# A change to a kernel

A Trainium2 kernel in raw Bass. Each change is traced through the code before it is run; then its result is given, and at the end why.

## The inputs

From the reference program:

~~~python
D_MODEL = 1024
BATCH = 1
SEQ = 1024
DEPTH = 1
CHUNK = 64
Q_BLOCK = 128
PLE_DIM = 256
D_FF = 4 * D_MODEL
EPS = 1e-6
GLA_HEADS = 4
GLA_DK = D_MODEL // 16
GLA_DV = D_MODEL // 8
GLA_GATE_RANK = 16
GLA_TAU = 16.0
GLA_WIDTH = GLA_HEADS * GLA_DV
MLA_HEADS = 8
MLA_NOPE = 64
MLA_ROPE = 32
MLA_V = 64
MLA_QK = MLA_NOPE + MLA_ROPE
MLA_Q_RANK = 256
MLA_KV_RANK = 128
MLA_WIDTH = MLA_HEADS * MLA_V
ROPE_THETA = 10000.0
D_MIX = GLA_WIDTH + MLA_WIDTH
IN_SPLITS = (GLA_HEADS * GLA_DK, GLA_HEADS * GLA_DK, GLA_WIDTH, GLA_GATE_RANK,
             GLA_WIDTH, MLA_Q_RANK, MLA_KV_RANK, MLA_ROPE)
D_IN = (GLA_HEADS * GLA_DK * 2 + GLA_WIDTH * 2 + GLA_GATE_RANK
        + MLA_Q_RANK + MLA_KV_RANK + MLA_ROPE)
POOL_WINDOWS = (2, 4, 8, 16)
N_POOL_GROUPS = len(POOL_WINDOWS)
POOL_WIDTH = D_MODEL // 2
POOL_GC = POOL_WIDTH // N_POOL_GROUPS
HEAD_DIM = 64
N_Q_HEADS = (D_MODEL // 2) // HEAD_DIM
N_KV_HEADS = 2
GROUP = N_Q_HEADS // N_KV_HEADS
WINDOW = 128
BLOCK = 128
def setup_inputs(seed=0):
    out = dict(first_inputs(seed))
    for name, value in second_inputs(seed + 1).items():
        if name != "x":
            out[name + "_2"] = value
    return out
def setup_inputs(seed=0):
    import zlib
    import numpy as np
    out = dict(_drawn_inputs(seed))
    spreads = {}
    factors = {'gla_gate_b': 2.89,
     'mla_q_norm': 6.879,
     'mla_kv_norm': 3.632,
     'qk_norm_q': 6.492,
     'qk_norm_k': 6.408,
     'ple_norm': 14.731,
     'b_ple_gate': 14.937,
     'b_in_2': 4.556,
     'attn_sinks_2': 8.0,
     'gla_gate_w2': 3.274,
     'gla_out_norm': 3.25}
    for name, (base, spread) in spreads.items():
        noise = np.random.default_rng([zlib.crc32(name.encode()), seed]).standard_normal(out[name].shape)
        drawn = base * np.exp(spread * noise) if base else spread * noise
        out[name] = __import__('jax').numpy.asarray(drawn.astype(out[name].dtype))
    for name, factor in factors.items():
        out[name] = (out[name] * factor).astype(out[name].dtype)
    return out
~~~

## The kernel

This version passes the check below. Parts that the changes do not touch are left out, as marked.

~~~python
import math
from contextlib import ExitStack
import concourse.bass as bass
import numpy as np
from concourse import mybir
F32 = mybir.dt.float32
F32R = mybir.dt.float32r
I32 = mybir.dt.int32
ACT = mybir.ActivationFunctionType
ALU = mybir.AluOpType
AX_X = mybir.AxisListType.X
P = 128
S = 1024
D = 1024
DT = D // P
HALF = 512
# ... lines 17 to 19 left out
GH, GDK, GDV, GRANK = 4, 64, 128, 16
NCH = S // CHUNK
MH, NOPE, ROPE, QKD = 8, 64, 32, 96
LEVELS = [32, 16, 8, 4, 2, 1]
PIECES = [(qt, c0, min((qt + 1) * P - c0, HALF)) for qt in range(WIN) for c0 in range(0, (qt + 1) * P, HALF)]
PIECES_T = [(half, kt, max(half * HALF, kt * P), (half + 1) * HALF - max(half * HALF, kt * P))
            for half in range(2) for kt in range(4 * half + 4)]
HD, NQ, NKV = 64, 8, 2
POOL_W = (2, 4, 8, 16)
NEG = -1e30
B_PP, B_WIN, B_WOUT, B_MLP1 = 0, 2, 18, 26
B_GATE, B_WIN2, B_MRG, B_WO2, B_MLP2, B_END = 90, 98, 108, 132, 140, 204
O_PP, O_WIN, O_WOUT, O_UP1, O_H1, O_GATE, O_WIN2, O_Y, O_WO2, O_UP2, O_H2 = (
    0, 2, 10, 18, 26, 58, 66, 74, 82, 90, 98)
C_ATTN, C_MLP, C_PLE, C_BPLE, C_MIXPRE, C_MIXPOST, C_MLPPRE, C_MLPPOST = range(0, 64, 8)
C_BIN, C_POOLS, C_GATEB, C_GOUT, C_QN, C_KVN, C_QKQ, C_QKK, C_SINK = 64, 90, 94, 96, 97, 99, 100, 101, 102
NCOL = 110
def build(nc, t):
    ctx = ExitStack()
    with ctx:
        base = (nc.sbuf_base + 31) // 32 * 32
        nc.bump_sbuf(int(207.75 * 1024) + base - nc.sbuf_base)
        def at(name, shape, kb, dt=F32):
            return nc.alloc_sbuf_tensor_at(name, shape, dt, offset=base + int(kb * 1024))
        def sem(name):
            return ctx.enter_context(nc.semaphore(name))
        XB, PB, QB_, WB, TB, RB, CB = 0, 32, 96, 160, 184, 192, 204
        X = at("X", [P, DT, S], XB)
        opP_hi, opP_lo = at("opP_hi", [P, DT, S], PB, F32R), at("opP_lo", [P, DT, S], PB + 32, F32R)
        opQ_hi, opQ_lo = at("opQ_hi", [P, DT, S], QB_, F32R), at("opQ_lo", [P, DT, S], QB_ + 32, F32R)
# ... lines 50 to 56 left out
        ident = at("ident", [P, P], CB + 0.5)
        col = at("col", [P, NCOL], CB + 1)
        small = at("small", [P, 64], CB + 1.5)
# ... lines 60 to 63 left out
        Z = at("Z", [P, 16, S], QB_)
        VT = at("VT", [P, WIN, 512], XB)
        Bc, E = at("Bc", [P, 2, S], XB + 16), at("E", [P, 2, S], XB + 24)
        KE = [at("KE0", [P, 2, S], TB), at("KE1", [P, 2, S], QB_ + 32)]
# ... lines 68 to 75 left out
        QX = at("QX", [P, 2, S], PB + 40)
        SQG = at("SQG", [P, 2, S], PB + 48)
        decay = small[:, 8:40]
        head_root = [KE[h // 2][:, h % 2, :] for h in range(GH)]
        head_gate = [E[:, 0, :], E[:, 1, :], Bc[:, 0, :], Bc[:, 1, :]]
        LSQ = at("LSQ", [P, 3, S], XB)
        LRT = at("LRT", [P, 2, S], XB + 16)
        QK = at("QK", [P, 2, 2, S], XB)
        SQ = at("SQ", [P, 2, S], XB + 16)
        SW = at("SW", [P, 2, S], XB + 24)
        RR = at("RR", [P, 2, S], PB)
        CT, SN = at("CT", [P, S], PB + 8), at("SN", [P, S], PB + 12)
        PT = at("PT", [P, 4, HALF], PB + 32)
        VA = at("VA", [P, 2, WIN, P], PB + 40)
# ... lines 90 to 105 stand in the diff
        O2 = at("O2", [P, 512], QB_ + 61)
        S2 = at("S2", [P, NQ, 256], QB_)
        P2 = at("P2", [P, NQ, 256], QB_ + 8)
        PT2 = at("PT2", [P, NQ, 2, P], QB_ + 40)
        kb2 = at("kb2", [P, 2, 256], QB_ + 48)
        mask2 = at("mask2", [P, 2, 256], QB_ + 50)
        qb2 = at("qb2", [P, 2, 4, P], RB + 8)
        wpool = at("wpool", [P, 4, P], RB + 4)
        icnt = at("icnt", [P, 4, 16], CB + 1.75)
        m8, e8, d8, r8 = (small[:, 48 + 0:56], small[:, 56:64], small[:, 8:16], small[:, 16:24])
        nm8 = small[:, 24:32]
        Xre = at("Xre", [P, DT, S], PB + 32)
        ps = ctx.enter_context(nc.psum_tensor("ps", [P, 8, HALF], F32))
        def banks(a, n):
            return ps[:, a:a + n, :].rearrange("p a b -> p (a b)")
# ... lines 121 to 123 left out
        operand_hi, operand_ready = sem("operand_hi"), sem("operand_ready")
        sq_done, ssq_done, stat_done, r_done = sem("sq_done"), sem("ssq_done"), sem("stat_done"), sem("r_done")
        x_landed = [sem(f"x_landed{k}") for k in range(DT)]
        x_back = [sem("x_back0"), sem("x_back1")]
        p_landed, cst_landed, ones_set = sem("p_landed"), sem("cst_landed"), sem("ones_set")
        pp_mm, pp_evac, pp_spilled = sem("pp_mm"), sem("pp_evac"), sem("pp_spilled")
        act_step, dve_step, pool_step = sem("act_step"), sem("dve_step"), sem("pool_step")
        relu_sq = sem("relu_sq")
        pp_back, gated, pp_used, x_upd = sem("pp_back"), sem("gated"), sem("pp_used"), sem("x_upd")
        y_stored = sem("y_stored")
        g = {n: sem("gla_" + n) for n in (
# ... lines 135 to 145 stand in the diff
        class Link:
            def __init__(self, eng, steps):
                self.eng, self.steps, self.n = eng, steps, 0
            def __call__(self, ins):
                ins.then_inc(self.steps, 1)
                self.n += 1
                self.eng.wait_ge(self.steps, self.n)
        def tile(ap, n):
            return ap[:, n, :] if isinstance(n, int) else ap[:, bass.ds(n, 1), :].rearrange("p a b -> p (a b)")
        def stream(eng, b0, n, body, n0=0):
            with eng.Fori(0, n // 2) as i:
                for j in range(2):
                    body(i * 2 + (b0 + j), i + b0 // 2, i * 2 + (n0 + j), j)
        block = ctx.enter_context(nc.Block())
        @block.sync
        def _(sp):
# ... lines 162 to 169 left out
            def head_weights(h, slot):
                if not isinstance(h, int) or h >= 2:
                    sp.wait_ge(m["job"], h * 12 - 20)
                sp.dma_start(wq_h[:, slot, :], t["w_uq"][bass.ds(h * P, P), :]).then_inc(m[f"w{slot}"], 16)
                sp.dma_start(wk_h[:, slot, :], t["w_uk"][bass.ds(h * P, P), :]).then_inc(m[f"w{slot}"], 16)
            def swap(h, slot):
                sp.wait_ge(m["nrm"], h * 2 + 2)
                if not isinstance(h, int) or h >= 1:
                    sp.wait_ge(m["rope"], h)
                sp.dma_start(SW[64:80, :, :], QK[80:96, slot, :, :]).then_inc(m["swap"], 16)
                sp.dma_start(SW[80:96, :, :], QK[64:80, slot, :, :]).then_inc(m["swap"], 16)
# ... lines 181 to 202 left out
        def _(pool):
            link = Link(pool, pool_step)
            pool.dma_start(col[:, :], t["cols"]).then_inc(cst_landed, 16)
            pool.dma_start(ident[:, :], t["ident"]).then_inc(cst_landed, 16)
            pool.dma_start(p_f[:, :, :], t["pT"].rearrange("(k p) n -> p k n", p=P)).then_inc(p_landed, 16)
            for k in range(DT):
# ... lines 209 to 216 left out
            pool.dma_start(gw2[0:GRANK, :], t["gw2"]).then_inc(g["w2"], 16)
            pool.dma_start(lmask[:, :, :], t["lmask"]).then_inc(g["consts"], 16)
            pool.dma_start(dmask[:, :], t["dmask"]).then_inc(g["consts"], 16)
            pool.wait_ge(stat_done, 1)
            link(pool.memset(reset[:, :], 1.0))
# ... lines 222 to 233 stand in the diff
            pool.wait_ge(m["consts"], 2)
            pool.memset(VA[:, 1, :, 0:64], 1.0).then_inc(m["consts"], 1)
            pool.wait_ge(m["consts"], 3)
# ... lines 237 to 243 stand in the diff
                    .then_inc(m["swn"], 1)
            pool.wait_ge(pp_spilled, 16)
            pool.wait_ge(operand_ready, O_H1 + 32)
            pool.dma_start(T[:, 1, :], t["pp_spill"][0:P, :]).then_inc(pp_back, 16)
            with pool.Fori(1, DT) as i:
# ... lines 249 to 251 left out
            pool.wait_ge(x_upd, DT)
            pool.dma_start(t["x_spill"].rearrange("(k p) n -> p k n", p=P), X[:, :, :]).then_inc(s["spill"], 16)
            pool.wait_ge(mm_done, B_WIN2)
            pool.dma_start(tabC[:, :], t["tabC"]).then_inc(s["consts"], 16)
            pool.dma_start(tabS[:, :], t["tabS"]).then_inc(s["consts"], 16)
# ... lines 257 to 275 stand in the diff
            for k in range(DT):
                pool.dma_start(Xre[:, k, :], t["x_spill"][k * P:(k + 1) * P, :]).then_inc(x_landed[k], 16)
            pool.wait_ge(s["mt"], DT)
            pool.dma_start(t["x_spill"].rearrange("(k p) n -> p k n", p=P), X[:, :, :]).then_inc(x2_spilled, 16)
            pool.wait_ge(x2_spilled, 16)
            pool.wait_ge(mm_done, B_MLP2 + 56)
            for k in range(DT):
                pool.dma_start(Xre[:, k, :], t["x_spill"][k * P:(k + 1) * P, :]).then_inc(x_landed[k], 16)
            for k in range(DT):
                pool.wait_ge(fin, k + 1)
                pool.dma_start(t["out"][k * P:(k + 1) * P, :], X[:, k, :]).then_inc(y_stored, 16)
            pool.wait_ge(y_stored, 16 * DT)
        @block.scalar
        def _(act):
            link = Link(act, act_step)
            def w_high(b, turn, slot):
# ... lines 292 to 294 left out
                act.activation(w_hi[:, slot, :], w_stage[:, slot, :], ACT.Copy).then_inc(w_hi_done, 1)
            def settle(done=ones_set, value=4):
                act.wait_ge(done, value)
# ... lines 298 to 301 left out
            def square(src, norm, n, waited=False):
                if not waited:
                    square_free(norm, n)
                act.activation(sqs[:, :], src, ACT.Square).then_inc(sq_done, 1)
            def one(ap, n):
                return ap[:, n:n + 1] if isinstance(n, int) else ap[:, bass.ds(n, 1)]
            def high(hi, src, cbase, n):
                settle()
                act.activation(tile(hi, n), src, ACT.Copy, scale=one(col, n + cbase)).then_inc(operand_hi, 1)
# ... lines 311 to 318 left out
            for k in range(2):
                act.activation(p_hi[:, k, :], p_f[:, k, :], ACT.Copy).then_inc(operand_hi, 1)
# ... lines 321 to 388 left out
            def evacuate(h, slot, j):
                bank, half = 6 + j % 2, slice(j % 2 * HALF, (j % 2 + 1) * HALF)
                act.wait_ge(m["job"], h * 12 + (j + 1))
                if j < 4:
                    rows = QKD if j < 2 else NOPE
# ... lines 394 to 413 left out
            def head(h, slot, more):
# ... lines 415 to 424 left out
            act.sem_inc(m["exp"], 2)
# ... lines 426 to 433 left out
            act.sem_inc(m["jev"], 2)
# ... lines 435 to 481 left out
            def gate_step(b, turn, n, slot):
# ... lines 483 to 485 left out
                act.activation(T[:, 0, :], T[:, 0, :], ACT.Sigmoid, bias=one(col, n + C_BPLE)).then_inc(gated, 1)
# ... lines 487 to 492 left out
            def win2_step(b, turn, n, slot):
                next_high(b, turn, slot)
                act.wait_ge(evac_done, b + 1)
                settle()
                act.activation(tile(Z2, n), tile(Z2, n), ACT.Identity, bias=one(col, n + C_BIN)).then_inc(s["z"], 1)
            stream(act, B_WIN2, 10, win2_step)
            act.wait_ge(s["spill"], 16)
            for gi in range(4):
                act.wait_ge(s["pmm"], gi + 1)
                act.activation(X[:, gi, :], banks(2 * (gi % 2), 2), ACT.Copy,
                               scale=col[:, C_POOLS + gi:C_POOLS + gi + 1]).then_inc(s["y"], 1)
            for w in range(2):
                act.wait_ge(s["vtr"], w + 1)
                act.activation(vpad[:, 1 + 4 * w:5 + 4 * w, :].rearrange("p a b -> p (a b)"), ps[:, 4 + w, :], ACT.Copy)\
                   .then_inc(s["vtc"], 1)
            act.wait_ge(s["rope"], 2)
            act.wait_ge(r_done, 4)
            def blocks_in(n, slot):
                if not isinstance(n, int) or n >= 2:
                    act.wait_ge(s["qk"], n - 1)
                cols = bass.ds(n * P, P)
# ... lines 514 to 561 stand in the diff
                    act.wait_ge(mm_done, B_WO2)
                act.activation(opQ_hi[:, k, :], X[:, k, :], ACT.Copy).then_inc(operand_hi, 1)
            def wo2_step(b, turn, n, slot):
                next_high(b, turn, slot)
                act.wait_ge(evac_done, b + 1)
                square(tile(X, n), 4, n)
            act.wait_ge(operand_ready, O_UP2)
            stream(act, B_WO2, 8, wo2_step)
            inverse_root(4, B_MLP2)
            for k in range(DT):
                act.wait_ge(s["mt"], k + 1)
                high(opP_hi, X[:, k, :], C_MLPPRE, k)
                square(X[:, k, :], 5, k)
            act.wait_ge(s["mt"], DT)
# ... lines 576 to 588 left out
        def _(v):
            link = Link(v, dve_step)
# ... lines 591 to 598 left out
            def low(hi, lo, src, count, n, cbase=None):
                v.wait_ge(operand_hi, n + (count + 1))
                h = tile(hi, n).bitcast(F32)
                if cbase is None:
                    ins = v.tensor_tensor(tile(lo, n), src, h, ALU.subtract)
                else:
                    ins = v.scalar_tensor_tensor(tile(lo, n), src, one(col, n + cbase), h, ALU.mult, ALU.subtract)
                ins.then_inc(operand_ready, 1)
# ... lines 607 to 637 left out
            v.tensor_tensor(LSQ[:, 0, :], LSQ[:, 0, :], LSQ[:, 1, :], ALU.add).then_inc(m["lat"], 1)
# ... lines 639 to 684 left out
            def states(pr):
                v.wait_ge(g["upd"], pr + 1)
                for c in range(NCH - 1):
# ... lines 688 to 690 left out
                    v.scalar_tensor_tensor(ST8[:, pr, c + 1, :], ST8[:, pr, c, :], decay[:, pr * NCH + c:pr * NCH + c + 1],
                                           u, ALU.mult, ALU.add).then_inc(g["states"], 1)
            def exponents(lv):
# ... lines 694 to 702 left out
                v.tensor_tensor(En[:, :, 1, :], Bn[:, :, 1, :], mid, ALU.subtract).then_inc(g["lexp"], 1)
                v.tensor_tensor(En[:, :, 0, :], mid, Bn[:, :, 0, :], ALU.subtract).then_inc(g["lexp"], 1)
            def factors(lv):
# ... lines 706 to 713 left out
                v.scalar_tensor_tensor(QE[lv % 2][:, :].rearrange("p (n l) -> p n l", l=size), qn[:, :, 1, :],
                                       GDK ** -0.5, En[:, :, 1, :], ALU.mult, ALU.mult).then_inc(g["lq"], 1)
                v.tensor_tensor(KE[lv % 2][:, :, :], k_t, E[:, :, :], ALU.mult).then_inc(g["lk"], 1)
# ... lines 717 to 734 left out
                    factors(lv + 1)
                merge(lv, 1)
                if lv == 0:
                    states(1)
            for h in range(GH):
# ... lines 740 to 753 stand in the diff
            link(v.tensor_scalar(kf[rows, :], ang[rows, :], 1.0 / (2 * math.pi), None, ALU.mult))
            link(v.tensor_copy(ki[rows, :], kf[rows, :]))
            link(v.tensor_copy(kf[rows, :], ki[rows, :]))
            c1 = 6.28125
            c2 = float(np.float32(np.round((2 * math.pi - c1) * 2 ** 20) / 2 ** 20))
            c3 = 2 * math.pi - c1 - c2
            for c in (c1, c2, c3):
# ... lines 761 to 769 stand in the diff
                    qk = QK[0:QKD, slot, a, :]
                    gain = col[0:QKD, C_QKQ + a:C_QKQ + a + 1]
                    v.scalar_tensor_tensor(qk, qk, gain, RR[0:QKD, a, :], ALU.mult, ALU.mult).then_inc(m["nrm"], 1)
            def rotate(h, slot):
# ... lines 774 to 779 stand in the diff
                v.tensor_tensor(qk, qk, SW[rows, :, :], ALU.add).then_inc(m["rope"], 1)
            def maximum(h, u):
                qt, c0, width = PIECES[u]
                sc = ps[:, u % 2, 0:width]
                v.wait_ge(m["scores"], h * 12 + (u + 1))
                if c0 + width == (qt + 1) * P:
                    v.memset(sc[0:64, width - 64:width], NEG).then_inc(m["corner"], 1)
                    v.wait_ge(m["corner"], h * 8 + (qt + 1))
                dst = mx8[:, qt:qt + 1] if c0 == 0 else mxb[:, qt - 4:qt - 3]
                v.tensor_reduce(dst, sc, AX_X, ALU.max).then_inc(m["red"], 1)
            def output(h, n, slot, half):
                o, sums = slice(64 * slot, 64 * slot + 64), slice(64 - 64 * slot, 128 - 64 * slot)
                v.wait_ge(m["pv"], h * 12 + (8 if half == 0 else 16))
                v.wait_ge(m["ofree"], h * 2 + (2 + half))
                v.reciprocal(T[o, half, 0:HALF], ps[sums, 4 + half, :]).then_inc(m["inv"], 1)
                v.wait_ge(m["inv"], h * 2 + (1 + half))
                dst = Z[o, 8 + n, half * HALF:(half + 1) * HALF] if isinstance(n, int) else \
                    Z[o, bass.ds(n + 8, 1), half * HALF:(half + 1) * HALF].rearrange("p a b -> p (a b)")
                v.tensor_tensor(dst, ps[o, 4 + half, :], T[o, half, 0:HALF], ALU.mult).then_inc(m["ofree"], 1)
            def head(h, n, n_before, slot, first, more):
                for u in range(12):
                    maximum(h, u)
                    if u == 3:
                        v.wait_ge(m["red"], h * 12 + 6)
                        v.sem_inc(m["mx"], 1)
# ... lines 805 to 807 left out
                v.tensor_tensor(mx8[:, 4:8], mx8[:, 4:8], mxb, ALU.max).then_inc(m["mx"], 1)
# ... lines 809 to 813 left out
            v.sem_inc(m["red"], 2)
            v.sem_inc(m["ofree"], 2)
            v.wait_ge(m["lat"], 4)
            normalise(0, 0)
            rotate(0, 0)
            for k in range(4):
                v.wait_ge(operand_hi, O_WOUT + k + 1)
                v.tensor_tensor(opP_lo[:, 4 + k, :], Z[:, 12 + k, :], opP_hi[:, 4 + k, :].bitcast(F32), ALU.subtract)\
                 .then_inc(operand_ready, 1)
# ... lines 823 to 875 left out
            def acc_down(b, turn, n, slot):
                next_low(b, turn, slot)
                v.wait_ge(mm_done, b + 1)
                v.tensor_tensor(tile(X, n), tile(X, n), banks(2 * slot, 2), ALU.add).then_inc(evac_done, 1)
            def first_down(b, turn, n, slot):
                next_low(b, turn, slot)
                v.wait_ge(mm_done, b + 1)
                v.tensor_copy(tile(X, n), banks(2 * slot, 2)).then_inc(evac_done, 1)
# ... lines 884 to 893 left out
            def gate_step(b, turn, n, slot):
                next_low(b, turn, slot)
                v.wait_ge(mm_done, b + 1)
                v.tensor_tensor(T[:, 0, :], banks(2 * slot, 2), R[:, :], ALU.mult).then_inc(evac_done, 1)
                v.wait_ge(gated, n + 1)
                v.wait_ge(pp_back, n * 16 + 16)
                v.tensor_tensor(T[:, 0, :], T[:, 0, :], T[:, 1, :], ALU.mult).then_inc(pp_used, 1)
                v.wait_ge(pp_used, n + 1)
                v.tensor_tensor(tile(X, n), tile(X, n), T[:, 0, :], ALU.add).then_inc(x_upd, 1)
                v.wait_ge(x_upd, n + 1)
                low(opP_hi, opP_lo, tile(X, n), O_WIN2, n, C_MIXPRE)
                add_square(3, n)
            stream(v, B_GATE, 8, gate_step)
            v.wait_ge(r_done, 4)
            v.wait_ge(mm_done, B_WIN2)
            def win2_step(b, turn, n, slot):
# ... lines 910 to 918 stand in the diff
                while step < width:
                    dst = T[:, slot, :]
                    v.tensor_copy(dst[:, 0:step], src[:, 0:step]).then_inc(dve_step, 1)
                    link.n += 1
                    link(v.tensor_tensor(dst[:, step:S], src[:, step:S], src[:, 0:S - step], ALU.add))
# ... lines 924 to 948 stand in the diff
                mk = mask2[:, 0 if first else 1, :]
                v.scalar_tensor_tensor(S2[:, :, :], banks(0, 4).rearrange("p (h k) -> p h k", k=256), HD ** -0.5,
                                       bc(mk.unsqueeze(1), [P, NQ, 256]), ALU.mult, ALU.add).then_inc(s["sc"], 1)
                v.wait_ge(s["sc"], n * 5 + 1)
                v.tensor_reduce(m8, S2[:, :, :], AX_X, ALU.max).then_inc(s["sc"], 1)
                v.wait_ge(s["sc"], n * 5 + 2)
                v.tensor_tensor(m8, m8, sink, ALU.max).then_inc(s["sc"], 1)
                v.wait_ge(s["sc"], n * 5 + 3)
# ... lines 957 to 986 stand in the diff
                    o = 3 * j + 2
                    b = i * 6 + (B_MRG + o)
                    next_low(b, None, o % 2)
                    v.wait_ge(mm_done, b + 1)
                    v.wait_ge(s["sig"], n * 2 + 2)
                    v.tensor_tensor(T[:, 0, :], T[:, 0, :], banks(4, 2), ALU.mult).then_inc(s["ptmp"], 1)
                    v.tensor_tensor(T[:, 1, :], T[:, 1, :], banks(6, 2), ALU.mult).then_inc(s["ptmp"], 1)
# ... lines 994 to 999 stand in the diff
            zero_squares(4)
            def wo2_step(b, turn, n, slot):
                next_low(b, turn, slot)
                v.wait_ge(mm_done, b + 1)
                v.tensor_copy(tile(X, n), banks(2 * slot, 2)).then_inc(evac_done, 1)
                add_square(4, n)
            stream(v, B_WO2, 8, wo2_step)
# ... lines 1007 to 1009 left out
            for k in range(DT):
                v.scalar_tensor_tensor(X[:, k, :], X[:, k, :], col[:, C_MIXPOST + k:C_MIXPOST + k + 1], R[:, :],
                                       ALU.mult, ALU.mult).then_inc(dve_step, 1)
                link.n += 1
                v.wait_ge(dve_step, link.n)
                v.wait_ge(x_landed[k], 32)
                v.tensor_tensor(X[:, k, :], X[:, k, :], Xre[:, k, :], ALU.add).then_inc(s["mt"], 1)
                v.wait_ge(s["mt"], k + 1)
                low(opP_hi, opP_lo, X[:, k, :], O_UP2, k, C_MLPPRE)
                add_square(5, k)
            def down2():
# ... lines 1021 to 1026 left out
                v.tensor_tensor(X[:, 7, :], X[:, 7, :], banks(2, 2), ALU.add).then_inc(evac_done, 1)
# ... lines 1028 to 1031 left out
            for k in range(DT):
# ... lines 1033 to 1035 left out
                v.tensor_tensor(X[:, k, :], X[:, k, :], Xre[:, k, :], ALU.add).then_inc(fin, 1)
        @block.tensor
        def _(pe):
            def product(psum, wslot, wcols, hi, lo, ks, ready=None, by_tile=False):
                for x, k in enumerate(ks):
                    if ready is not None:
                        pe.wait_ge(operand_ready, ready(k))
# ... lines 1043 to 1180 left out
            def job(g):
# ... lines 1182 to 1207 left out
            def scores_of(h, slot, u):
                qt, c0, width = PIECES[u]
# ... lines 1210 to 1221 left out
            def scores_t(h, slot, more, u):
                half, kt, q0, width = PIECES_T[u]
# ... lines 1224 to 1232 left out
            def values(h, slot, u):
                half, kt, q0, width = PIECES_T[u]
# ... lines 1235 to 1240 left out
            def head(h, slot, more):
# ... lines 1242 to 1256 left out
            pe.sem_inc(m["pv"], 4)
            for j in range(10):
                make(0, 0, j)
            pe.wait_ge(m["job"], 10)
            pe.sem_inc(m["job"], 2)
# ... lines 1262 to 1266 left out
            pe.wait_ge(m["exp"], 12 * MH + 2)
# ... lines 1268 to 1282 left out
            for gi in range(4):
                pe.wait_ge(s["pool"], gi + 1)
                if gi >= 2:
                    pe.wait_ge(s["y"], gi - 1)
# ... lines 1287 to 1289 left out
                mm.then_inc(s["pmm"], 1)
            pe.wait_ge(s["z"], 10)
            for w in range(2):
                for x in range(4):
                    mm = pe.transpose(ps[:, 4 + w, x * P:(x + 1) * P], Z2[:, 9, (4 * w + x) * P:(4 * w + x + 1) * P], ident[:, :])
                mm.then_inc(s["vtr"], 1)
            pe.wait_ge(s["vtc"], 2)
            pe.wait_ge(s["zero"], 2)
            pe.wait_ge(s["y"], 4)
            def scores2(n, slot):
                pe.wait_ge(s["blk"], n * 2 + 2)
                if not isinstance(n, int) or n >= 1:
                    pe.wait_ge(s["sc"], n * 5 - 4)
                for par in range(2):
                    for i in range(4):
                        h = 4 * par + i
# ... lines 1306 to 1327 stand in the diff
                        mm = pe.matmul(ps[:, 7, h * HD:(h + 1) * HD], PT2[:, h, kt, :],
# ... lines 1329 to 1347 stand in the diff
                        o = 3 * j + q
                        b = i * 6 + (B_MRG + o)
                        dense(opP_hi, opP_lo, None)(b, None, None, o % 2)
                    o = 3 * j + 2
                    b = i * 6 + (B_MRG + o)
                    pe.wait_ge(w_lo_done, b + 1)
                    pe.wait_ge(s["mrg"], i * 2 + (j + 1))
                    product(4, o % 2, wcols, opQ_hi, opQ_lo, range(4), lambda k: O_Y + k + 1)
                    product(6, o % 2, lambda x: wcols(x + 4), opQ_hi, opQ_lo, range(4, 8), lambda k: O_Y + k + 1)\
                        .then_inc(mm_done, 1)
            stream(pe, B_WO2, 8, dense(opQ_hi, opQ_lo, lambda k: O_WO2 + k + 1))
            statistic(4)
            mlp(B_MLP2, 5, opP_hi, opP_lo, O_UP2, opQ_hi, opQ_lo, O_H2)
            statistic(6)
def _layout(i):
    c = np.ascontiguousarray
    f = {k: np.asarray(v) for k, v in i.items()}
    def blocks(w):
# ... lines 1366 to 1368 left out
    q, k, v, low, r, cq, ckv, kr = np.split(w_in, np.cumsum([256, 256, 512, 16, 512, 256, 128]), axis=1)
    z = np.zeros((D, 48), np.float32)
    misc = np.concatenate([low, z, kr, z[:, :32]], axis=1)
# ... lines 1372 to 1377 left out
        for gi in range(4):
# ... lines 1379 to 1387 left out
    stream = np.concatenate(
# ... lines 1389 to 1405 left out
    ukv = f["mla_w_ukv"][0].reshape(P, 8, 2, 64)
    tok = np.arange(P)
    lmask = np.zeros((P, len(LEVELS), CHUNK), np.int32)
    for lv, size in enumerate(LEVELS):
        tt = np.concatenate([np.arange(n * 2 * size + size, (n + 1) * 2 * size) for n in range(P // (2 * size))])
        lmask[:, lv] = (tok[:, None] // (2 * size) == tt[None] // (2 * size)) & (tok[:, None] % (2 * size) < size)
    inv = (10000.0 ** (-np.arange(0, 32, 2, dtype=np.float32) / np.float32(32))).astype(np.float32)
    inv2 = (500000.0 ** (-np.arange(0, 16, 2, dtype=np.float32) / np.float32(16))).astype(np.float32)
    a2 = (np.arange(S, dtype=np.float32)[None] * inv2[:, None]).astype(np.float32)
    tabC, tabS = np.ones((P, S), np.float32), np.zeros((P, S), np.float32)
    for o in (0, 64):
        tabC[o:o + 8] = tabC[o + 8:o + 16] = np.cos(a2)
        tabS[o:o + 8], tabS[o + 8:o + 16] = -np.sin(a2), np.sin(a2)
    rel = tok[:, None] + P - np.arange(256)[None]
    band = (rel >= 0) & (rel < 128)
    mask2 = np.stack([np.where(band & (np.arange(256) >= P)[None], 0, NEG), np.where(band, 0, NEG)], 1).astype(np.float32)
    icnt = np.stack([1.0 / np.minimum(np.arange(16) + 1, w) for w in POOL_W]).astype(np.float32)
    return {
# ... lines 1424 to 1431 stand in the diff
        "icnt": c(np.broadcast_to(icnt[None], (P, 4, 16))), "w_pool": c(f["w_pool_2"][0].transpose(1, 0, 2)),
    }
def kernel(**inputs):
    import concourse.bacc as bacc
    from concourse.bass_utils import run_bass_kernel_spmd as run
# ... lines 1437 to 1446 left out
~~~

## The check

Each version is built for the chip and then run in the instruction-level simulator with its race detector on. The run must end, and the outputs must be finite and agree with the reference within bounds. A version can fail by a data race, a semaphore race, a deadlock, NaN or inf, wrong values, a read of memory that it has not written, or a refusal by the build. The simulator fills memory that was never written with NaN and refuses most reads of bytes that still belong to an earlier tile.

## Change 1, to the kernel above

~~~diff
--- before.py
+++ after.py
@@ -90,16 +90,15 @@
         wq_h = at("wq_h", [P, 2, 192], RB)
         wk_h = at("wk_h", [P, 2, 64], RB + 1.5)
         wv_m = at("wv_m", [P, 512], RB + 2)
-        freq = at("freq", [P, 1], QB_ + 20)
-        sgn = at("sgn", [P, 1], QB_ + 20.03125)
+        freq = small[:, 52:53]
         mrow = at("mrow", [P, P], QB_ + 20.5)
-        pos_i = at("pos_i", [P, S], QB_ + 24, I32)
-        ang, kf, ki = at("ang", [P, S], XB + 16), at("kf", [P, S], XB + 20), at("ki", [P, S], XB + 24, I32)
+        pos_i = at("pos_i", [P, S], XB + 28, I32)
+        ang, kf, ki = at("ang", [P, S], PB + 56), at("kf", [P, S], PB + 60), at("ki", [P, S], XB + 24, I32)
         mx8 = small[:, 40:48]
         mxb = small[:, 48:52]
         Z2 = at("Z2", [P, 10, S], QB_)
         tabC, tabS = at("tabC", [P, S], QB_ + 40), at("tabS", [P, S], QB_ + 44)
-        swq = at("swq", [P, 4, S], QB_)
+        swq = at("swq", [P, 4, S], XB + 16)
         swk = at("swk", [P, S], QB_ + 48)
         kpad = at("kpad", [P, P + S], QB_ + 52)
         vpad = at("vpad", [P, WIN + 1, P], QB_ + 56.5)
@@ -135,11 +134,11 @@
             "consts", "w2", "logit", "lin", "soft", "cum", "exps", "kdec", "ln", "tr", "trc", "upd", "states",
             "lexp", "lq", "lk", "lmm", "lcp", "out", "oraw", "sq", "nst", "rn", "sig", "gated", "fin")}
         m = {n: sem("mla_" + n) for n in (
-            "w0", "w1", "wv", "misc", "consts", "stat", "r", "lat", "tab", "angle", "sin", "job", "jev", "sq", "rr", "nrm",
+            "w0", "w1", "wv", "misc", "consts", "stat", "r", "lat", "angle", "sin", "job", "jev", "sq", "rr", "nrm",
             "swap", "swn", "rope", "scores", "corner", "red", "mx", "st", "exp", "pv", "inv", "ofree", "krot", "ln")}
         s = {n: sem("swa_" + n) for n in (
-            "consts", "z", "pool", "ptmp", "pmm", "y", "vtr", "vtc", "zero", "swap", "rope", "blk", "qk", "sc", "mx",
-            "exp", "den", "tra", "tca", "trb", "tcb", "pv", "on", "otr", "otc", "spill", "sig", "mrg", "mt")}
+            "consts", "z", "pool", "ptmp", "pmm", "y", "vtr", "vtc", "zero", "swap", "rope", "swn", "blk", "qk", "sc", "mx",
+            "exp", "den", "tra", "tca", "pv", "on", "otr", "otc", "spill", "sig", "mrg", "mt")}
         fin, x2_spilled = sem("fin"), sem("x2_spilled")
         def bc(ap, shape):
             return ap.to_broadcast(shape)
@@ -222,12 +221,10 @@
             pool.memset(reset[:, :].rearrange("p (c k) -> p c k", k=CHUNK)[:, :, 0:1], 0.0).then_inc(g["cum"], 1)
             pool.wait_ge(evac_done, B_WOUT)
             pool.dma_start(wv_m[:, :], t["w_uv"]).then_inc(m["wv"], 16)
-            pool.wait_ge(g["out"], GH)
+            pool.dma_start(freq[64:96, :], t["freq"]).then_inc(m["misc"], 16)
             pool.wait_ge(g["gated"], GH)
+            pool.dma_start(pos_i[64:96, :], t["positions"].partition_broadcast(ROPE)).then_inc(m["misc"], 16)
             pool.wait_ge(g["fin"], GH)
-            pool.dma_start(freq[64:96, :], t["freq"]).then_inc(m["misc"], 16)
-            pool.dma_start(sgn[64:96, :], t["sgn"]).then_inc(m["misc"], 16)
-            pool.dma_start(pos_i[64:96, :], t["positions"].partition_broadcast(ROPE)).then_inc(m["misc"], 16)
             pool.memset(QK[96:97, :, 1, :], -1.0).then_inc(m["consts"], 1)
             pool.wait_ge(m["consts"], 1)
             pool.memset(VA[:, 0, :, 64:128], 1.0).then_inc(m["consts"], 1)
@@ -237,7 +234,7 @@
             pool.memset(mrow[0:1, 0:64], 0.0).then_inc(m["consts"], 1)
             pool.wait_ge(m["consts"], 4)
             pool.memset(mrow[0:1, 64:128], NEG).then_inc(m["consts"], 1)
-            pool.wait_ge(m["tab"], 2)
+            pool.wait_ge(m["sin"], 2)
             with pool.Fori(0, MH) as h:
                 pool.wait_ge(m["swap"], h * 32 + 32)
                 pool.tensor_tensor(SW[64:96, :, :], SW[64:96, :, :], bc(SN[64:96, :].unsqueeze(1), [ROPE, 2, S]), ALU.mult)\
@@ -257,19 +254,21 @@
             pool.dma_start(icnt[:, :, :], t["icnt"]).then_inc(s["consts"], 16)
             pool.wait_ge(r_done, 4)
             pool.dma_start(wpool[:, :, :], t["w_pool"]).then_inc(s["consts"], 16)
+            pool.wait_ge(s["spill"], 16)
             pool.memset(kpad[:, 0:P], 0.0).then_inc(s["zero"], 1)
             pool.memset(vpad[:, 0, :], 0.0).then_inc(s["zero"], 1)
             pool.memset(swk[:, :], 0.0).then_inc(s["zero"], 1)
-            pool.wait_ge(s["pool"], 4)
-            pool.wait_ge(s["pmm"], 4)
             pool.memset(swq[:, :, :], 0.0).then_inc(s["zero"], 1)
             pool.wait_ge(s["zero"], 4)
-            pool.wait_ge(s["z"], 9)
-            for a in (0, 64):
-                for u, v in ((a, a + 8), (a + 8, a)):
-                    pool.dma_start(swq[u:u + 8, :, :], Z2[v:v + 8, 4:8, :]).then_inc(s["swap"], 16)
-                    pool.dma_start(swk[u:u + 8, :], Z2[v:v + 8, 8, :]).then_inc(s["swap"], 16)
-            pool.wait_ge(s["rope"], 2)
+            for z, sw, tiles in ((8, swq[:, :, :], slice(4, 8)), (9, swk[:, :].unsqueeze(1), slice(8, 9))):
+                pool.wait_ge(s["z"], z)
+                for a in (0, 64):
+                    for u, v in ((a, a + 8), (a + 8, a)):
+                        pool.dma_start(sw[u:u + 8], Z2[v:v + 8, tiles, :]).then_inc(s["swap"], 16)
+            pool.wait_ge(s["swap"], 128)
+            pool.wait_ge(s["consts"], 64)
+            for sw, n in ((swq[:, :, :], 4), (swk[:, :].unsqueeze(1), 1)):
+                pool.tensor_tensor(sw, sw, bc(tabS[:, :].unsqueeze(1), [P, n, S]), ALU.mult).then_inc(s["swn"], 1)
             pool.dma_start(mask2[:, :, :], t["mask2"]).then_inc(s["consts"], 16)
             pool.wait_ge(mm_done, B_WO2)
             pool.wait_ge(s["spill"], 16)
@@ -514,48 +513,60 @@
                 settle()
                 act.activation(qb2[:, slot, :, :], Z2[:, 4:8, cols], ACT.Copy).then_inc(s["blk"], 1)
                 act.activation(kb2[:, slot, :], kpad[:, bass.ds(n * P, 2 * P)], ACT.Copy).then_inc(s["blk"], 1)
-            def attend(n, slot, more):
-                if more:
-                    blocks_in(n + 1, 1 - slot)
+            def weights(n):
                 act.wait_ge(s["mx"], n + 1)
                 if not isinstance(n, int) or n >= 1:
-                    act.wait_ge(s["trb"], n)
+                    act.wait_ge(s["tra"], n * 4)
                     act.wait_ge(s["den"], n)
                 for h in range(NQ):
                     act.activation(P2[:, h, :], S2[:, h, :], ACT.Exp, bias=nm8[:, h:h + 1], accum_out=d8[:, h:h + 1])\
                        .then_inc(s["exp"], 1)
                 act.activation(e8, m8, ACT.Exp).then_inc(s["exp"], 1)
-                for name, half in (("tra", 0), ("trb", 1)):
-                    act.wait_ge(s[name], n + 1)
-                    if half == 0 and (not isinstance(n, int) or n >= 1):
+            def attend(n, slot, more, blocks):
+                for q in range(4):
+                    act.wait_ge(s["tra"], n * 4 + (q + 1))
+                    if q == 0 and (not isinstance(n, int) or n >= 1):
                         act.wait_ge(s["pv"], n)
-                    act.activation(PT2[:, 4 * half:4 * half + 4, :, :].rearrange("p a b c -> p (a b c)"), banks(4, 2), ACT.Copy)\
-                       .then_inc(s["tca" if half == 0 else "tcb"], 1)
+                    act.activation(PT2[:, 2 * q:2 * q + 2, :, :].rearrange("p a b c -> p (a b c)"), ps[:, 4 + q % 2, :],
+                                   ACT.Copy).then_inc(s["tca"], 1)
+                if more:
+                    weights(n + 1)
+                if blocks:
+                    blocks_in(n + 2, slot)
                 act.wait_ge(s["otr"], n + 1)
                 settle()
                 act.activation(X[:, 4:8, bass.ds(n * P, P)], ps[:, 6, :].rearrange("p (a b) -> p a b", a=4), ACT.Copy)\
                    .then_inc(s["otc"], 1)
             blocks_in(0, 0)
-            attend(0, 0, True)
+            blocks_in(1, 1)
+            weights(0)
             with act.Fori(0, 3) as i:
-                attend(i * 2 + 1, 1, True)
-                attend(i * 2 + 2, 0, True)
-            attend(7, 1, False)
-            act.wait_ge(s["y"], 4)
-            act.wait_ge(s["otc"], 8)
-            for k in range(DT):
+                attend(i * 2, 0, True, True)
+                attend(i * 2 + 1, 1, True, True)
+            attend(6, 0, True, False)
+            attend(7, 1, False, False)
+            def split_y(k):
+                if k == 0:
+                    act.wait_ge(s["y"], 4)
+                if k == 4:
+                    act.wait_ge(s["otc"], 8)
                 act.activation(opQ_hi[:, k, :], X[:, k, :], ACT.Copy).then_inc(operand_hi, 1)
-            act.wait_ge(operand_ready, O_WO2)
-            with act.Fori(0, 4) as i:
+            def merged(i, first):
                 for j in range(2):
                     for q in range(3):
                         o = 3 * j + q
                         next_high(i * 6 + (B_MRG + o), i * 3 + (B_MRG + o) // 2, o % 2)
+                        if first and o < 2:
+                            for k in range(4 * o, 4 * o + 4):
+                                split_y(k)
                         if q < 2:
                             act.wait_ge(evac_done, i * 6 + (B_MRG + o + 1))
                             settle()
                             act.activation(T[:, q, :], T[:, q, :], ACT.Sigmoid,
                                            bias=one(col, i * 2 + (C_BIN + 10 + 8 * q + j))).then_inc(s["sig"], 1)
+            merged(0, True)
+            with act.Fori(1, 4) as i:
+                merged(i, False)
             for k in range(DT):
                 act.wait_ge(s["mrg"], k + 2)
                 if k == 0:
@@ -740,14 +751,7 @@
                 gr = Z[:, 12 + h, :]
                 v.wait_ge(g["sig"], h + 1)
                 v.tensor_tensor(gr, gr, head_gate[h], ALU.mult).then_inc(g["gated"], 1)
-            for h in range(GH):
-                o, gr = Z[:, 4 + h, :], Z[:, 12 + h, :]
-                v.wait_ge(g["rn"], h + 1)
-                link(v.scalar_tensor_tensor(o, o, col[:, C_GOUT:C_GOUT + 1], head_root[h], ALU.mult, ALU.mult))
-                v.wait_ge(g["gated"], h + 1)
-                v.tensor_tensor(gr, gr, o, ALU.mult).then_inc(g["fin"], 1)
-            v.wait_ge(m["misc"], 48)
-            v.wait_ge(m["job"], 10)
+            v.wait_ge(m["misc"], 32)
             rows = slice(64, 96)
             link(v.tensor_copy(ang[rows, :], pos_i[rows, :]))
             link(v.tensor_scalar(ang[rows, :], ang[rows, :], freq[rows, :], None, ALU.mult))
@@ -761,9 +765,12 @@
                 link(v.scalar_tensor_tensor(ang[rows, :], kf[rows, :], -c, ang[rows, :], ALU.mult, ALU.add))
             pi32 = float(np.nextafter(np.float32(math.pi), np.float32(0)))
             v.tensor_scalar(ang[rows, :], ang[rows, :], pi32, -pi32, ALU.min, ALU.max).then_inc(m["angle"], 1)
-            v.wait_ge(m["sin"], 2)
-            v.tensor_scalar(SN[rows, :], SN[rows, :], sgn[rows, :], None, ALU.mult).then_inc(m["tab"], 1)
-            v.sem_inc(m["tab"], 1)
+            for h in range(GH):
+                o, gr = Z[:, 4 + h, :], Z[:, 12 + h, :]
+                v.wait_ge(g["rn"], h + 1)
+                link(v.scalar_tensor_tensor(o, o, col[:, C_GOUT:C_GOUT + 1], head_root[h], ALU.mult, ALU.mult))
+                v.wait_ge(g["gated"], h + 1)
+                v.tensor_tensor(gr, gr, o, ALU.mult).then_inc(g["fin"], 1)
             def normalise(h, slot):
                 v.wait_ge(m["rr"], h + 1)
                 for a in range(2):
@@ -774,6 +781,8 @@
                 qk = QK[rows, slot, :, :]
                 v.wait_ge(m["nrm"], h * 2 + 2)
                 v.wait_ge(m["swap"], h * 32 + 32)
+                if isinstance(h, int) and h == 0:
+                    v.wait_ge(m["sin"], 2)
                 v.tensor_tensor(qk, qk, bc(CT[rows, :].unsqueeze(1), [ROPE, 2, S]), ALU.mult).then_inc(m["angle"], 1)
                 v.wait_ge(m["angle"], h + 2)
                 v.wait_ge(m["swn"], h + 1)
@@ -910,9 +919,8 @@
                 next_low(b, turn, slot)
                 v.wait_ge(mm_done, b + 1)
                 v.tensor_tensor(tile(Z2, n), banks(2 * slot, 2), R[:, :], ALU.mult).then_inc(evac_done, 1)
-            stream(v, B_WIN2, 10, win2_step)
-            v.wait_ge(s["consts"], 64)
-            for gi, width in enumerate(POOL_W):
+            def pooled(gi):
+                width = POOL_W[gi]
                 v.wait_ge(s["z"], gi + 1)
                 u = Z2[:, gi, :]
                 src, step, slot = u, 1, 0
@@ -924,25 +932,33 @@
                     src, step, slot = dst, step * 2, 1 - slot
                 head = T[:, slot, 0:16]
                 link(v.tensor_tensor(head, src[:, 0:16], icnt[:, gi, :], ALU.mult))
-                link(v.scalar_tensor_tensor(src[:, 16:S], src[:, 16:S], 1.0 / width, u[:, 16:S], ALU.mult, ALU.subtract))
-                link(v.tensor_tensor(src[:, 0:16], head, u[:, 0:16], ALU.subtract))
-                v.tensor_copy(u, src).then_inc(s["pool"], 1)
+                v.tensor_tensor(u[:, 0:16], head, u[:, 0:16], ALU.subtract).then_inc(dve_step, 1)
+                link.n += 1
+                v.scalar_tensor_tensor(u[:, 16:S], src[:, 16:S], 1.0 / width, u[:, 16:S], ALU.mult, ALU.subtract)\
+                 .then_inc(s["pool"], 1)
                 v.wait_ge(s["pool"], gi + 1)
-            for a, (z, sw) in enumerate(((Z2[:, 4:8, :], swq[:, :, :]), (Z2[:, 8:9, :], swk[:, :].unsqueeze(1)))):
-                n = 4 if a == 0 else 1
-                v.wait_ge(s["swap"], 128)
-                v.tensor_tensor(sw, sw, bc(tabS[:, :].unsqueeze(1), [P, n, S]), ALU.mult).then_inc(dve_step, 1)
-                link.n += 1
-                link(v.tensor_tensor(z, z, bc(tabC[:, :].unsqueeze(1), [P, n, S]), ALU.mult))
-                if a == 0:
-                    v.tensor_tensor(z, z, sw, ALU.add).then_inc(s["rope"], 1)
-                else:
-                    v.wait_ge(s["zero"], 1)
-                    v.tensor_tensor(kpad[:, P:P + S], Z2[:, 8, :], swk[:, :], ALU.add).then_inc(s["rope"], 1)
+                v.wait_ge(dve_step, link.n)
+            for n in range(0, 10, 2):
+                if n:
+                    if n == 2:
+                        v.wait_ge(s["consts"], 48)
+                    pooled(n // 2 - 1)
+                for j in range(2):
+                    win2_step(B_WIN2 + n + j, None, n + j, j)
+            v.wait_ge(s["swap"], 128)
+            q_z = Z2[:, 4:8, :]
+            v.wait_ge(s["z"], 9)
+            v.tensor_tensor(Z2[:, 8, :], Z2[:, 8, :], tabC[:, :], ALU.mult).then_inc(dve_step, 1)
+            link.n += 1
+            link(v.tensor_tensor(q_z, q_z, bc(tabC[:, :].unsqueeze(1), [P, 4, S]), ALU.mult))
+            v.wait_ge(s["swn"], 1)
+            v.tensor_tensor(q_z, q_z, swq[:, :, :], ALU.add).then_inc(s["rope"], 1)
+            v.wait_ge(s["swn"], 2)
+            v.tensor_tensor(kpad[:, P:P + S], Z2[:, 8, :], swk[:, :], ALU.add).then_inc(s["rope"], 1)
             v.wait_ge(s["rope"], 2)
             v.wait_ge(s["consts"], 80)
             sink = col[:, C_SINK:C_SINK + NQ]
-            def attend(n, slot, first):
+            def shift(n, first):
                 v.wait_ge(s["qk"], n + 1)
                 if not isinstance(n, int) or n >= 1:
                     v.wait_ge(s["exp"], n * 9)
@@ -957,30 +973,38 @@
                 v.tensor_scalar(nm8, m8, -1.0, None, ALU.mult).then_inc(s["sc"], 1)
                 v.wait_ge(s["sc"], n * 5 + 4)
                 v.tensor_tensor(m8, sink, m8, ALU.subtract).then_inc(s["mx"], 1)
+            def reciprocals(n):
                 v.wait_ge(s["exp"], n * 9 + 9)
+                if not isinstance(n, int) or n >= 1:
+                    v.wait_ge(s["on"], n)
                 v.tensor_tensor(r8, d8, e8, ALU.add).then_inc(s["sc"], 1)
                 v.wait_ge(s["sc"], n * 5 + 5)
                 v.reciprocal(r8, r8).then_inc(s["den"], 1)
+            def output2(n):
                 v.wait_ge(s["den"], n + 1)
                 v.wait_ge(s["pv"], n + 1)
                 if not isinstance(n, int) or n >= 1:
                     v.wait_ge(s["otr"], n)
                 v.tensor_tensor(O2[:, :].rearrange("p (h d) -> p h d", d=HD), ps[:, 7, :].rearrange("p (h d) -> p h d", d=HD),
                                 bc(r8.unsqueeze(2), [P, NQ, HD]), ALU.mult).then_inc(s["on"], 1)
-            attend(0, 0, True)
+            shift(0, True)
+            reciprocals(0)
             with v.Fori(0, 7) as i:
-                attend(i + 1, 0, False)
-            v.wait_ge(s["otc"], 8)
-            for k in range(DT):
-                low(opQ_hi, opQ_lo, X[:, k, :], O_Y, k)
+                shift(i + 1, False)
+                output2(i)
+                reciprocals(i + 1)
+            output2(7)
             v.sem_inc(s["mrg"], 1)
-            with v.Fori(0, 4) as i:
+            def merged(i, first):
                 for j in range(2):
                     n = i * 2 + j
                     for q in range(2):
                         o = 3 * j + q
                         b = i * 6 + (B_MRG + o)
                         next_low(b, None, o % 2)
+                        if first and o < 2:
+                            for k in range(4 * o, 4 * o + 4):
+                                low(opQ_hi, opQ_lo, X[:, k, :], O_Y, k)
                         v.wait_ge(mm_done, b + 1)
                         v.wait_ge(s["mrg"], n + 1)
                         v.tensor_tensor(T[:, q, :], banks(2 * (o % 2), 2), R[:, :], ALU.mult).then_inc(evac_done, 1)
@@ -994,6 +1018,9 @@
                     v.wait_ge(s["ptmp"], n * 2 + 2)
                     v.sem_inc(evac_done, 1)
                     v.tensor_tensor(tile(X, n), T[:, 0, :], T[:, 1, :], ALU.add).then_inc(s["mrg"], 1)
+            merged(0, True)
+            with v.Fori(1, 4) as i:
+                merged(i, False)
             v.wait_ge(s["mrg"], DT + 1)
             for k in range(DT):
                 low(opQ_hi, opQ_lo, X[:, k, :], O_WO2, k)
@@ -1306,22 +1333,28 @@
                         mm = pe.matmul(banks(0, 4)[:, h * 256:(h + 1) * 256], qb2[64 * par:64 * par + 64, slot, i, :],
                                        kb2[64 * par:64 * par + 64, slot, :], start=True, stop=True)
                 mm.then_inc(s["qk"], 1)
-            def attend(n, slot, more):
-                pe.wait_ge(s["exp"], n * 9 + 9)
-                for name, done, half in (("tra", "tcb", 0), ("trb", "tca", 1)):
-                    if half == 1:
-                        pe.wait_ge(s[done], n + 1)
-                    elif not isinstance(n, int) or n >= 1:
-                        pe.wait_ge(s[done], n)
-                    for h in range(4 * half, 4 * half + 4):
-                        for kt in range(2):
-                            mm = pe.transpose(banks(4, 2)[:, ((h % 4) * 2 + kt) * P:((h % 4) * 2 + kt + 1) * P],
-                                              P2[:, h, kt * P:(kt + 1) * P], ident[:, :])
-                    mm.then_inc(s[name], 1)
+            def outputs_t(n):
+                pe.wait_ge(s["on"], n + 1)
+                if not isinstance(n, int) or n >= 1:
+                    pe.wait_ge(s["otc"], n)
+                for f in range(4):
+                    mm = pe.transpose(ps[:, 6, f * P:(f + 1) * P], O2[:, f * P:(f + 1) * P], ident[:, :])
+                mm.then_inc(s["otr"], 1)
+            def attend(n, slot, first, more):
                 if more:
                     scores2(n + 1, 1 - slot)
-                pe.wait_ge(s["tcb"], n + 1)
-                if not isinstance(n, int) or n >= 1:
+                if not first:
+                    outputs_t(n - 1)
+                pe.wait_ge(s["exp"], n * 9 + 9)
+                for q in range(4):
+                    if not first or q >= 2:
+                        pe.wait_ge(s["tca"], n * 4 + (q - 1))
+                    for x in range(4):
+                        mm = pe.transpose(ps[:, 4 + q % 2, x * P:(x + 1) * P], P2[:, 2 * q + x // 2, x % 2 * P:(x % 2 + 1) * P],
+                                          ident[:, :])
+                    mm.then_inc(s["tra"], 1)
+                pe.wait_ge(s["tca"], n * 4 + 4)
+                if not first:
                     pe.wait_ge(s["on"], n)
                 for h in range(NQ):
                     for kt in range(2):
@@ -1329,19 +1362,14 @@
                                        vpad[:, bass.ds(n + kt, 1), (h // 4) * HD:(h // 4 + 1) * HD].rearrange("p a b -> p (a b)"),
                                        start=(kt == 0), stop=(kt == 1))
                 mm.then_inc(s["pv"], 1)
-                pe.wait_ge(s["on"], n + 1)
-                if not isinstance(n, int) or n >= 1:
-                    pe.wait_ge(s["otc"], n)
-                for f in range(4):
-                    mm = pe.transpose(ps[:, 6, f * P:(f + 1) * P], O2[:, f * P:(f + 1) * P], ident[:, :])
-                mm.then_inc(s["otr"], 1)
             scores2(0, 0)
-            attend(0, 0, True)
+            attend(0, 0, True, True)
             with pe.Fori(0, 3) as i:
-                attend(i * 2 + 1, 1, True)
-                attend(i * 2 + 2, 0, True)
-            attend(7, 1, False)
-            pe.wait_ge(s["otc"], 8)
+                attend(i * 2 + 1, 1, False, True)
+                attend(i * 2 + 2, 0, False, True)
+            attend(7, 1, False, False)
+            outputs_t(7)
+            pe.wait_ge(s["sc"], 40)
             with pe.Fori(0, 4) as i:
                 for j in range(2):
                     for q in range(2):
@@ -1424,8 +1452,8 @@
         "w_stream": c(stream), "xT": c(f["x"][0].T), "pT": c(f["p"][0, 0].T), "cols": c(cols),
         "ident": np.eye(P, dtype=np.float32), "lmask": lmask,
         "dmask": (np.eye(P) * GDK ** -0.5).astype(np.float32), "gw2": c(f["gla_gate_w2"][0]),
-        "w_uv": c(ukv[:, :, 1].reshape(P, 512)), "freq": np.tile(inv, 2)[:, None],
-        "sgn": np.repeat(np.float32([-1, 1]), 16)[:, None], "positions": c(f["positions"][0].astype(np.int32)),
+        "w_uv": c(ukv[:, :, 1].reshape(P, 512)), "freq": np.concatenate([-inv, inv])[:, None],
+        "positions": c(f["positions"][0].astype(np.int32)),
         "w_uq": c(f["mla_w_uq"][0].reshape(2, P, 8, 96).transpose(2, 1, 0, 3).reshape(8 * P, 192)),
         "w_uk": c(ukv[:, :, 0].transpose(1, 0, 2).reshape(8 * P, 64)),
         "tabC": tabC, "tabS": tabS, "mask2": mask2,
~~~

### Trace

1. The diff in order.
- Buffers: `freq` goes to `small[:, 52:53]`; `sgn` is dropped; `pos_i` goes to XB+28, `ang`/`kf` to PB+56/PB+60; `swq` goes to XB+16. `swk`, `kpad`, `mask2` stay.
- Semaphores: `m["tab"]`, `s["trb"]`, `s["tcb"]` go; `s["swn"]` comes.
- Pool, MLA part: `freq` and `pos_i` loads come earlier, the `g["out"]` wait goes, and the `m["tab"]` wait becomes `m["sin"]`.
- Pool, window part: a `s["spill"]` wait is added, `pool`/`pmm`/`rope` waits are removed, swap DMAs are split by `z`, and the `tabS` products move to pool with `s["swn"]`.
- ACT: attention is split into `weights`/`attend`, with `PT2` in quarters over banks 4 and 5; `split_y` moves into the merge.
- DVE: angles come before the `fin` loop; pooling is interleaved with WIN2, `consts` is waited at 48, the rope is reordered, and attention is software-pipelined.
- PE: `outputs_t` lags by a block, and `sc` 40 replaces `otc` 8.
- Host: `freq` is signed.

2. The MLA angle buffers. `ang` and `kf` occupy PB+56..64, which is `opP_lo[:, 6:8]`. DVE writes that after `rotate(0, 0)`, which now contains `v.wait_ge(m["sin"], 2)`, so ACT's sine work has finished. `pos_i` (XB+28) is head_gate[1] = `E[:, 1, :]`; pool waits `g["gated"]` GH before that load. `ki` (XB+24) is `E[:, 0, :]`, and DVE reaches it after `m["misc"]` 32, which follows that wait. `SW` (XB+24..32) is filled only after `nrm` 2, later in DVE's program. The GLA buffers of lines 68 to 75 are left out, so other users of PB+56..64 cannot be tested.

3. The signed frequency. `np.concatenate([-inv, inv])` gives sin(-a) on rows 64..79 and sin(a) on 80..95, the old `sgn` effect. The cosine lines are left out. `misc` gets 2*16 = 32, matching the wait. `freq` column 52 lies past `mxb` (48:52), and `m8` (48:56) is used only later. Pool's `m["sin"]` 2 covers its read of `SN`.

4. `swq` over `X[:, 4:8, :]`. Do X's readers finish before pool's memset? Pool waits `r_done` 4 (all squares of X are reduced) and `s["spill"]` 16 (the spill DMA landed). ACT's first write to `X[:, 4:8]` comes after `act.wait_ge(s["rope"], 2)`, and the last `swq` read is the add that raises `rope` to 1. No clash shows here.

5. `s["swap"]`: two groups of four DMAs pairs of rows, by count: for `swq` a in {0, 64} times two = 4, and `swk` 4, so 8*16 = 128. The wait is for the full total, so it is exact.

6. `s["consts"]`. Pool issues `tabC`, `tabS`, `icnt`, then after `r_done` 4 `wpool`: 64 in all. DVE formerly waited 64 and now has `v.wait_ge(s["consts"], 48)`. Can 48 arrive without `icnt`? Nothing printed makes `wpool` wait for `icnt`; the Trainium skill (DMA page) says DMAs sharing a semaphore can fill each other's counts, and one queue does not order completion. So on the chip tabC+tabS+wpool may meet 48. Whether the detector treats one pool queue as ordered is not settled by the code. PE's read of `wpool` formerly followed DVE's 64 through `s["pool"]`; now it does only if one of the left-out PE lines waits. This is a possible semaphore or data race.

7. `mask2` against `swk`. `swk` is [P, 1024] fp32 at QB_+48: bytes 48..52 KiB. `mask2` is [P, 2, 256] fp32 at QB_+50: 2048 bytes, 50..52 KiB. They share `swk[:, 512:1024]`. Before the change, pool had `pool.wait_ge(s["rope"], 2)` directly before the `mask2` load, so the read of `swk` had ended. That wait is removed. What replaces it? Pool now runs `wait swap 128`, `wait consts 64`, two products with `.then_inc(s["swn"], 1)`, then at once `pool.dma_start(mask2[:, :, :], t["mask2"])`.

8. Following the reader. DVE does `v.wait_ge(s["swn"], 2)` and then `v.tensor_tensor(kpad[:, P:P + S], Z2[:, 8, :], swk[:, :], ALU.add)`. Before that read it has the `tabC` product over four tiles and the `swq` add. The DMA depends on neither `rope` nor any DVE increment after `swap` 128, so its write and DVE's read of `swk[:, 512:1024]` have no order on any schedule. Pool does not wait on `swn` either, so its own product on `swk` and the DMA's write are also unordered: the DMA runs on its own engines, and issue order is no completion order. Later waits (`v.wait_ge(s["consts"], 80)`) order the mask's readers, not its writing against `swk`. Values could also be spoiled (-1e30 entering K), but the race comes first.

9. Attention counts. `sc` rises 4 in `shift(n)` and 1 in `reciprocals(n)`; the waits n*5+1..5 fit, and PE's `n * 5 - 4` for block 1 is 1, meaning bank 0..3 scores of block 0 were read. At the end `sc` = 40. `tra` is 4 per block: `weights(1)` waits 4, the last waits 28. PE's `tca` wait for n=0, q=2 is 1; for n=1, q=0 it is 3, when bank 4 (its last user was q=2) has been copied; for n=7, q=3 it is 30, when bank 5's q=1 copy is done. These close.

10. Deadlock check for a middle trip, n=3. PE runs scores2(4) (needs `blk` 10, given by `blocks_in(4)` in ACT's attend(2), after `weights(3)`), then `outputs_t(2)` (needs `on` 3). ACT's attend(2) reaches `blocks_in(4)` without needing `otr` 3, and DVE reaches output2(2) after shift(3), whose scores were issued a trip earlier. DVE's reciprocals(3) needs `weights(3)`, issued before ACT's `otr` wait. No cycle appears.

11. The merge. `opQ_hi` k=4..7 waits `otc` 8; `opQ_lo` starts after output2(7), which follows `pv` 8, so `PT2` is no longer read. `O2` under `opQ_lo[:, 7]` is covered by `otc` 8 through `operand_hi`. PE's third product waits `O_Y + k + 1`. Nothing fails here.

12. Weighing. The `mask2` load over a live `swk` is unordered on every schedule, both against DVE's `kpad` add and pool's product. The 48 wait comes earlier in the run and may be reported as a semaphore race, but that depends on how pool-queue DMAs are ordered by the detector. The forecast is a data race on QB_+50..52 KiB, caused by the lost `rope` wait.

Verdict before the run: it fails with a data race (chance of passing: 4 in 100).

### Result

The version failed with a semaphore race.

~~~text
SemaphoreRace: DVE (I-3720) waits for semaphore $192 swa_consts >= 48, which can be met by Pool (I-413) (incremented it to 16), Pool (I-414) (incremented it to 32), Pool (I-415) (incremented it to 48) and also by Pool (I-414) (incremented it to 32), Pool (I-415) (incremented it to 48), Pool (I-417) (incremented it to 64): on hardware the wait may pass after either.
~~~

## Trying a fix

Step 6 found it: DVE's 48 is met by Pool's I-413 to I-415 (`tabC`, `tabS`, `icnt`), or by I-417 (`wpool`) replacing I-413; 64 counts all four. Steps 7 and 8 stand too. Early `pool` counts also no longer cover WIN2's last evacuations, likely needed by PE.

~~~diff
--- before.py
+++ after.py
@@ -270,4 +270,5 @@
             for sw, n in ((swq[:, :, :], 4), (swk[:, :].unsqueeze(1), 1)):
                 pool.tensor_tensor(sw, sw, bc(tabS[:, :].unsqueeze(1), [P, n, S]), ALU.mult).then_inc(s["swn"], 1)
+            pool.wait_ge(s["rope"], 2)
             pool.dma_start(mask2[:, :, :], t["mask2"]).then_inc(s["consts"], 16)
             pool.wait_ge(mm_done, B_WO2)
@@ -942,5 +943,5 @@
                 if n:
                     if n == 2:
-                        v.wait_ge(s["consts"], 48)
+                        v.wait_ge(s["consts"], 64)
                     pooled(n // 2 - 1)
                 for j in range(2):
@@ -1308,4 +1309,5 @@
             stream(pe, B_WIN2, 10, dense(opP_hi, opP_lo, lambda k: O_WIN2 + k + 1))
             pe.wait_ge(evac_done, B_MRG)
+            pe.wait_ge(evac_done, B_MRG)
             for gi in range(4):
                 pe.wait_ge(s["pool"], gi + 1)
~~~

At 64 all four loads have landed, and `mask2` follows Pool's own 64. `rope` 2 puts both `swk` reads before its overwrite. `evac_done` 108 frees banks 0 to 3 before the pooling products. None of these waits closes a cycle: `wpool` needs only `r_done` 4, `rope` 2 only `swn` 2, and DVE evacuates without the pooling products. The main risk is a hidden race over PB+56..64, whose other users are left out. Chance of passing: 77 in 100.

The patched version passed the check.

The run confirms that the three edits together pass; the patched version was not run on a chip. The 64 cures the reported fault; `rope` 2 puts back the order that the change took from the `mask2` load. The `evac_done` edit changes nothing: the patch's own context shows the same `pe.wait_ge(evac_done, B_MRG)` already standing on the line before it. So banks 0 to 3 were already guarded, and the early `pool` counts exposed no fault there. "`wpool` needs only `r_done` 4" is false: Pool also waits `mm_done` `B_WIN2`. "`rope` 2 only `swn` 2" is false: DVE must also have finished all ten WIN2 steps, and `swn` 2 covers only the first nine through `z` 9. Neither omission closes a cycle in the printed code.

## Why change 1 failed

The deciding rule is in the Trainium skill's DMA page: DMAs in flight on one semaphore can fill each other's counts, and one queue does not order completion. Before the change DVE waited for 64, which needs all four loads. `mask2`, the fifth, could not fill in, because its load followed `rope` 2 and so DVE's own 64.

A run on a chip could read wrong bytes. `pooled(0)` reads `icnt` behind this wait. A late load would give stale bytes. The wait for `r_done` 4 before `wpool` may leave the earlier loads time to land, but nothing orders them (not run).

The trace in hindsight. Step 6 reached the cause. It then left open "Whether the detector treats one pool queue as ordered", though the DMA page it cited says completion is unordered, and the message settles it: the wait "may pass after either".

Step 12 misjudged the outcome. It called the 48 wait earlier in the run, yet made its report depend on the detector and forecast a data race on `mask2` instead. That the wait can be met by two sets is equally fixed by the code, and DVE meets it before `pooled(0)`, well ahead of the `kpad` add.

Steps 7 and 8 found a second fault that the message does not report. The patched version mends it with `pool.wait_ge(s["rope"], 2)`, but no run showed that fault by itself.

The recounts in steps 5, 9 and 10 hold.

To carry over. When a change lowers a wait on a semaphore shared by several DMAs, count every DMA that may be in flight on it by then. A threshold below their full total can be met by different sets, even when one queue issues them all. A DMA that the wait does not count is safe only if its increment is ordered after the wait, or after the increments that the wait counts.
